# A change to a kernel

A Trainium2 kernel in Tile for eight cores. Each change is traced through the code before it is run; then its result is given, and at the end why.

## The inputs

From the reference program:

~~~python
D_MODEL = 1024
BATCH = 1
SEQ = 1024
DEPTH = 1
A_HEADS = 4
A_HEAD_DIM = 64
A_WIDTH = A_HEADS * A_HEAD_DIM
IDX_HEADS = 4
IDX_DIM = 64
TOPK_MAX = 256
B_GROUPS = 4
B_WIDTH = 256
B_GROUP_DIM = B_WIDTH // B_GROUPS
CHUNK = 128
C_HEADS = 4
C_HEAD_DIM = 32
C_V_DIM = 2 * C_HEAD_DIM
C_WIDTH = C_HEADS * C_V_DIM
N_BRANCH = 3
D_FF = 4 * D_MODEL
Q_BLOCK = 128
EPS = 1e-6
NEG = -1e30
IN_SIZES = (
    A_WIDTH, A_WIDTH, A_WIDTH,
    IDX_HEADS * IDX_DIM, IDX_DIM, IDX_HEADS,
    2 * B_WIDTH,
    C_HEADS * 2 * C_HEAD_DIM,
    C_HEADS * 2 * C_HEAD_DIM,
    C_WIDTH,
    N_BRANCH * D_MODEL,
)
N_IN = sum(IN_SIZES)
kernel_name = "hybrid_dsa_gmlp_diffattn_gated"
_first_inputs = setup_float32
_narrow_inputs = setup_float32
~~~

The reference program's inputs, by name, type and shape, before any split over the cores:

~~~text
x: bfloat16 [1, 1024, 1024]
attn_norm_g: bfloat16 [1, 1024]
w_in: bfloat16 [1, 1024, 5444]
idx_k_norm_g: bfloat16 [1, 64]
idx_k_norm_b: bfloat16 [1, 64]
sgu_norm_g: bfloat16 [1, 256]
sgu_norm_b: bfloat16 [1, 256]
sgu_w_s: bfloat16 [1, 4, 128, 128]
sgu_b_s: bfloat16 [1, 4, 128]
diff_lambda: bfloat16 [1, 4, 32]
diff_subln_g: bfloat16 [1, 64]
w_branch_a: bfloat16 [1, 256, 1024]
w_branch_b: bfloat16 [1, 256, 1024]
w_branch_c: bfloat16 [1, 256, 1024]
w_out: bfloat16 [1, 1024, 1024]
mlp_norm_g: bfloat16 [1, 1024]
w_ff1: bfloat16 [1, 1024, 4096]
w_ff2: bfloat16 [1, 4096, 1024]
final_norm_g: bfloat16 [1024]
~~~

## The kernel

This version passes the check below.

~~~python
import numpy as np
import ml_dtypes
import concourse.bass as bass
import concourse.tile as tile
from concourse import mybir
from concourse.masks import make_identity
F32 = mybir.dt.float32
F16 = mybir.dt.float16
BF = mybir.dt.bfloat16
I16 = mybir.dt.int16
AF = mybir.ActivationFunctionType
OP = mybir.AluOpType
AX = mybir.AxisListType
ALL = [list(range(8))]
EPS = 1e-6
NEGV = -(2.0 ** 100)
UT, UK = 2.0 ** 60, 2.0 ** 80
def input_shard_spec():
    return {"x": (None, ("core_a", "core_b", "hbm"), None)}
def kernel(tc, ins, outs):
    nc = tc.nc
    V, A, G, PE, SY = nc.vector, nc.scalar, nc.gpsimd, nc.tensor, nc.sync
    pos = np.arange(1024)
    cap_t = np.where(pos[None, :] <= pos[:, None], 16256.0, -16256.0)
    cap_d = nc.inline_tensor(cap_t.astype(ml_dtypes.bfloat16), name="cap_tbl")
    p = np.arange(128)
    tri_t = np.concatenate([np.where(p[None, :] <= p[:, None], 0.0, NEGV), np.where(p[None, :] >= p[:, None], 0.0, NEGV)], axis=1)
    tri_d = nc.inline_tensor(tri_t.astype(ml_dtypes.bfloat16), name="tri_tbl")
    from contextlib import ExitStack
    es = ExitStack()
    cp = es.enter_context(tc.tile_pool(name="cp", bufs=1))
    wp = es.enter_context(tc.tile_pool(name="wp", bufs=10))
    sp = es.enter_context(tc.tile_pool(name="sp", bufs=3))
    st = es.enter_context(tc.tile_pool(name="st", bufs=4))
    ps = es.enter_context(tc.psum_pool(name="ps", bufs=2))
    def after(ld, target):
        tc.add_manual_dep(ld.ins, target.ins.name, mybir.DependencyInfo(mybir.DependencyClass.Sync, mybir.DependencyReason.DATA), reason="order of loads")
    w_in = ins["w_in"][0]
    loads = []
    def ld(dst, src):
        i = SY.dma_start(out=dst, in_=src)
        loads.append(i)
        return i
    def throttle(n):
        if len(loads) > n:
            after(loads[-1], loads[-1 - n])
    def wt():
        return wp.tile([128, 8, 512], BF, name="w", tag="w")
    def wcols(t, o, a, b):
        return ld(t[:, :, o:o + b - a], w_in[:, a:b].rearrange("(k p) n -> p k n", p=128))
    xt = cp.tile([128, 1024], BF, name="xt")
    ld(xt[:], ins["x"][0])
    g12 = cp.tile([16, 128], BF, name="g12")
    ld(g12[0:8, :], ins["attn_norm_g"][0].rearrange("(k p) -> k p", p=128))
    ld(g12[8:16, :], ins["mlp_norm_g"][0].rearrange("(k p) -> k p", p=128))
    w_idx = wt()
    wcols(w_idx, 0, 768, 1092)
    kgb = cp.tile([128, 2], BF, name="kgb")
    for i in range(2):
        ld(kgb[64 * i:64 * i + 64, 0:1], ins["idx_k_norm_g"].rearrange("a d -> d a"))
        ld(kgb[64 * i:64 * i + 64, 1:2], ins["idx_k_norm_b"].rearrange("a d -> d a"))
    w_qk = wt()
    wcols(w_qk, 0, 1604, 2116)
    w_cv = wt()
    wcols(w_cv, 0, 2116, 2372)
    pid = SY.partition_id()
    tri = cp.tile([128, 2, 128], BF, name="tri")
    ld(tri[:], tri_d[:].rearrange("p (a b) -> p a b", a=2))
    cap = cp.tile([128, 1024], BF, name="cap")
    ika = cp.tile([128, 8, 128], F16, name="ika")
    cr = cp.tile([128, 8, 128], F16, name="cr")
    yr = cp.tile([128, 8, 64], F16, name="yr")
    kva = cp.tile([128, 8, 520], F16, name="kva")
    es.enter_context(tc.manual_schedule(engines={mybir.EngineType.PE, mybir.EngineType.Activation, mybir.EngineType.DVE, mybir.EngineType.Pool}))
    ecc = ExitStack()
    cc = ecc.enter_context(tc.collective(replica_groups=ALL, shared_outs=[ika[:], cr[:], yr[:], kva[:]], sems=4))
    warm = cp.tile([128, 512], BF, name="warm")
    V.memset(warm[:], 0.5)
    kqT = cp.tile([34, 2, 8, 128], F16, name="kqT")
    G.memset(kqT[32:34, 1, :, :], 256.0)
    mpad = cp.tile([128, 8, 34], F16, name="mpad")
    G.memset(mpad[:], 0.0)
    zt = cp.tile([128, 128], BF, name="zt")
    G.memset(zt[:], 0.0)
    wa0 = st.tile([128, 1], F32, name="wa0")
    A.activation(wa0[:], warm[:, 0:1], AF.Square)
    mhalf = cp.tile([128, 4], F32, name="mhalf")
    G.memset(mhalf[:], -0.5)
    idb = cp.tile([128, 128], BF, name="idb")
    make_identity(nc, idb[:])
    idf = cp.tile([128, 128], F16, name="idf")
    make_identity(nc, idf[:])
    ones = cp.tile([128, 1024], BF, name="ones")
    vaug = cp.tile([128, 8, 65], F16, name="vaug")
    kvm = cp.tile([128, 520], F16, name="kvm")
    def warmup(n, tag="O"):
        pw = ps.tile([128, 512], F32, name="pw", tag=tag)
        for _ in range(n):
            PE.matmul(pw[:], warm[:, 0:128], warm[:], start=True, stop=True)
    warmup(6)
    def rstd_of(ss, n, mul):
        m = st.tile([128, n], F32, name="rs_m", tag=f"rs_m{n}")
        V.tensor_scalar(m[:], ss, mul, EPS, OP.mult, OP.add)
        r = st.tile([128, n], F32, name="rs_r", tag=f"rs_r{n}")
        G.tensor_tensor(r[:], m[:], mhalf[:, 0:n], OP.pow)
        return r
    def rstd_two(s):
        m = st.tile([128, 1], F32, name="rs_m", tag="rs_m1")
        V.tensor_scalar(m[:], s[:, 0:1], s[:, 1:2], EPS, OP.add, OP.add)
        r = st.tile([128, 1], F32, name="rs_r", tag="rs_r1")
        G.tensor_tensor(r[:], m[:], mhalf[:, 0:1], OP.pow)
        return r
    def transpose4(src, ident, dt):
        t = ps.tile([128, 4, 128], dt, name="tp", tag="T")
        for k in range(4):
            PE.transpose(t[:, k, :], src[:, k * 128:(k + 1) * 128], ident[:])
        return t
    def bcast(ap, shape):
        return ap.to_broadcast(shape)
    j1 = sp.tile([128, 1024], BF, name="j1", tag="junk", bufs=1)
    s1 = st.tile([128, 2], F32, name="s1")
    A.activation(j1[:, 0:512], xt[:, 0:512], AF.Square, scale=1.0 / 32, accum_out=s1[:, 0:1])
    V.scalar_tensor_tensor(j1[:, 512:1024], xt[:, 512:1024], 1.0 / 1024, xt[:, 512:1024], OP.mult, OP.mult, accum_out=s1[:, 1:2])
    r1 = rstd_two(s1)
    tg = ps.tile([128, 16], BF, name="tg", tag="T")
    PE.transpose(tg[:], g12[:], idb[0:16, 0:16])
    gT = cp.tile([128, 16], F32, name="gT")
    A.copy(gT[:], tg[:])
    warmup(3)
    xh = cp.tile([128, 1024], F16, name="xh")
    V.tensor_scalar(xh[:], xt[:], r1[:], None, OP.mult)
    hT = cp.tile([128, 8, 128], F16, name="hT")
    th = [ps.tile([128, 5, 128], F16, name="th", tag="T") for _ in range(2)]
    for k in (5, 6, 7):
        PE.transpose(th[1][:, k - 5, :], xh[:, k * 128:(k + 1) * 128], idf[:])
    for k in range(5):
        PE.transpose(th[0][:, k, :], xh[:, k * 128:(k + 1) * 128], idf[:])
    for k in (5, 6, 7):
        A.activation(hT[:, k, :], th[1][:, k - 5, :], AF.Copy, scale=gT[:, k:k + 1])
    for a, b in ((0, 3), (3, 5)):
        V.tensor_tensor(hT[:, a:b, :], th[0][:, a:b, :], bcast(gT[:, a:b].unsqueeze(2), [128, b - a, 128]), OP.mult)
    pik = ps.tile([128, 512], F32, name="pik", tag="O")
    for k in range(8):
        PE.matmul(pik[:, 0:68], hT[:, k, :], w_idx[:, k, 256:324], start=(k == 0), stop=(k == 7))
    bst = st.tile([128, 6], F32, name="bst")
    V.bn_stats(bst[:], pik[:, 0:64])
    mv = st.tile([128, 2], F32, name="mv")
    V.bn_aggr(mv[:], bst[:])
    rk = rstd_of(mv[:, 1:2], 1, 1.0)
    piq = ps.tile([128, 512], F32, name="piq", tag="O")
    for c in range(2):
        for k in range(8):
            PE.matmul(piq[:, c * 128:c * 128 + 128], w_idx[:, k, c * 128:c * 128 + 128], hT[:, k, :], start=(k == 0), stop=(k == 7))
    qiT = cp.tile([128, 2, 128], F16, name="qiT")
    A.activation(qiT[:].rearrange("p c t -> p (c t)"), piq[:, 0:256], AF.Copy, scale=2.0 ** -6)
    kn = sp.tile([128, 2, 64], F16, name="kn", bufs=1)
    V.tensor_scalar(kn[:], bcast(pik[:, 0:64].unsqueeze(1), [128, 2, 64]), mv[:, 0:1], rk[:], OP.subtract, OP.mult)
    tk = ps.tile([128, 128], F16, name="tk", tag="T")
    PE.transpose(tk[:], kn[:].rearrange("p a d -> p (a d)"), idf[:])
    pc = ps.tile([128, 512], F32, name="pc", tag="O")
    for k in range(8):
        PE.matmul(pc[:], hT[:, k, :], w_qk[:, k, :], start=(k == 0), stop=(k == 7))
    ikm = cp.tile([128, 128], F16, name="ikm")
    i_ikm = V.tensor_scalar(ikm[:], tk[:], kgb[:, 0:1], kgb[:, 1:2], OP.mult, OP.add)
    inc = cc.remote_dma_broadcast_einops(ika[:], ikm[:], remote_sem=cc.sems[0], repeat="R p f -> S p R f")
    cc.wait_inc(cc.sems[0], inc, acquire=[ika[:]])
    wi = cp.tile([128, 4], F32, name="wi")
    V.tensor_copy(wi[:], pik[:, 64:68])
    wa_ = st.tile([128, 1], F32, name="wa_")
    V.tensor_reduce(wa_[:], wi[:], AX.X, OP.max, apply_absolute_value=True)
    V.tensor_scalar(wa_[:], wa_[:], 1e-30, None, OP.max)
    wr_ = st.tile([128, 1], F32, name="wr_")
    V.reciprocal(wr_[:], wa_[:])
    V.tensor_scalar(wi[:], wi[:], wr_[:], None, OP.mult)
    dw = cp.tile([128, 4, 128], F16, name="dw")
    for h in range(4):
        i_dw = V.tensor_scalar(dw[:, h, :], idf[:], wi[:, h:h + 1], None, OP.mult)
    pcv = ps.tile([128, 512], F32, name="pcv", tag="T")
    for k in range(8):
        PE.matmul(pcv[:, 0:256], hT[:, k, :], w_cv[:, k, 0:256], start=(k == 0), stop=(k == 7))
    cs = cp.tile([128, 8, 128], F16, name="cs")
    A.copy(cs[:, :, 0:32], pc[:, 0:256].rearrange("p (m d) -> p m d", m=8))
    A.copy(cs[:, :, 32:64], pc[:, 256:512].rearrange("p (m d) -> p m d", m=8))
    for c in range(2):
        i_cs = A.copy(cs[:, c:8:2, 64:128], pcv[:, 0:256].rearrange("p (m d) -> p m d", m=4))
    inc = cc.remote_dma_broadcast_einops(cr[:], cs[:], remote_sem=cc.sems[1], rearrange="R P S F -> S P R F")
    cc.wait_inc(cc.sems[1], inc, acquire=[cr[:]])
    after(ld(cap[:], cap_d[bass.ds(pid * 128, 128), :]), i_ikm)
    vgb = cp.tile([128, 2, 256], BF, name="vgb")
    ld(vgb[:, 0, :], ins["sgu_norm_g"][0].partition_broadcast(128))
    ld(vgb[:, 1, :], ins["sgu_norm_b"][0].partition_broadcast(128))
    bs4 = cp.tile([4, 128], BF, name="bs4")
    ld(bs4[:], ins["sgu_b_s"][0])
    wsg = cp.tile([128, 4, 128], BF, name="wsg")
    ld(wsg[:], ins["sgu_w_s"][0].rearrange("g t s -> t g s"))
    dl = cp.tile([128, 4, 32], BF, name="dl")
    ld(dl[:], ins["diff_lambda"][0].partition_broadcast(128))
    slg = cp.tile([128, 1], BF, name="slg")
    for i in range(2):
        ld(slg[i * 64:(i + 1) * 64, :], ins["diff_subln_g"].rearrange("a d -> d a"))
    w_uv = wt()
    after(ld(w_uv[:, 0:4, :], w_in[0:512, 1092:1604].rearrange("(k p) n -> p k n", p=128)), i_dw)
    uv2 = ld(w_uv[:, 4:8, :], w_in[512:1024, 1092:1604].rearrange("(k p) n -> p k n", p=128))
    w_aq = wt()
    aq_ = wcols(w_aq, 0, 0, 512)
    w_av = wt()
    wcols(w_av, 0, 512, 768)
    throttle(2)
    big = []
    def big_ld(dst, src):
        k = dst.shape[1] // 2
        for i in range(2):
            big.append(ld(dst[:, i * k:i * k + k], src[:, i * k:i * k + k]))
            if len(big) > 3:
                after(big[-1], big[-4])
    def ld_br(nm):
        t = wt()
        v = t[:, 0:4, :].rearrange("p (k n) c -> p k (n c)", k=2)
        big_ld(v, ins[nm][0].rearrange("(k p) n -> p k n", p=128))
        w_br.append(v)
    w_g = []
    w_br = []
    for i in (1, 2, 0):
        if i == 0:
            ld_br("w_branch_b")
        for n in range(2):
            t = wt()
            a = 2372 + 1024 * i + 512 * n
            big_ld(t[:], w_in[:, a:a + 512].rearrange("(k p) n -> p k n", p=128))
            w_g.append(t)
    ld_br("w_branch_c")
    ld_br("w_branch_a")
    w_o = []
    for i in range(2):
        t = wt()
        big_ld(t[:], ins["w_out"][0][:, 512 * i:512 * (i + 1)].rearrange("(k p) n -> p k n", p=128))
        w_o.append(t)
    w1 = []
    for i in range(8):
        t = wt()
        big_ld(t[:], ins["w_ff1"][0][:, 512 * i:512 * (i + 1)].rearrange("(k p) n -> p k n", p=128))
        w1.append(t)
    fg = cp.tile([128, 1024], BF, name="fg")
    after(ld(fg[:], ins["final_norm_g"][:].partition_broadcast(128)), big[-2])
    w2 = []
    for i in range(8):
        t = wt()
        n, q = i // 4, i % 4
        big_ld(t[:], ins["w_ff2"][0][1024 * q:1024 * (q + 1), 512 * n:512 * n + 512].rearrange("(k p) n -> p k n", p=128))
        w2.append(t)
    am2_ = st.tile([128, 2], F32, name="am2_")
    def dots(dst, h, n):
        b0 = 64 * (h % 2)
        PE.matmul(dst, qiT[b0:b0 + 64, h // 2, :], ika[b0:b0 + 64, 4 * n:4 * n + 4, :].rearrange("p r t -> p (r t)"), start=True, stop=True)
    rl = [[sp.tile([128, 2, 512], F16, name="rl", bufs=4) for _ in range(2)] for _ in range(2)]
    def wsum(n):
        psc = ps.tile([128, 512], F32, name="psc", tag="O")
        for h in range(4):
            PE.matmul(psc[:], dw[:, h, :], rl[n][h // 2][:, h % 2, :], start=(h == 0), stop=(h == 3))
        return psc
    pd = [ps.tile([128, 2, 512], F32, name="pd", tag="S") for _ in range(2)]
    for hp in range(2):
        for j in range(2):
            dots(pd[hp][:, j, :], 2 * hp + j, 0)
    pdt = [ps.tile([128, 512], F32, name="pdt", tag="T") for _ in range(2)]
    for j in range(2):
        dots(pdt[j][:], j, 1)
    i_r = A.activation(rl[0][0][:], pd[0][:], AF.Relu)
    after(uv2, i_r)
    after(aq_, i_r)
    V.tensor_scalar(rl[0][1][:], pd[1][:], 0.0, None, OP.max)
    pd3 = ps.tile([128, 2, 512], F32, name="pd", tag="S")
    for j in range(2):
        dots(pd3[:, j, :], 2 + j, 1)
    for j in range(2):
        A.activation(rl[1][0][:, j, :], pdt[j][:], AF.Relu)
    sc0 = wsum(0)
    V.tensor_scalar(rl[1][1][:], pd3[:], 0.0, None, OP.max)
    V.tensor_reduce(am2_[:, 0:1], sc0[:], AX.X, OP.max, apply_absolute_value=True)
    sc1 = wsum(1)
    V.tensor_reduce(am2_[:, 1:2], sc1[:], AX.X, OP.max, apply_absolute_value=True)
    tq = ps.tile([64, 8, 128], F16, name="tq", tag="T")
    for r in range(8):
        PE.transpose(tq[:, r, :], cr[:, r, 0:64], idf[:])
    warmup(4, "T")
    for a in range(0, 8, 4):
        for c in range(2):
            A.copy(kqT[0:32, c, a:a + 4, :], tq[32 * c:32 * c + 32, a:a + 4, :])
    qcT, kcT = kqT[0:32, 0, :, :], kqT[0:32, 1, :, :]
    am = st.tile([128, 1], F32, name="am")
    V.tensor_scalar(am[:], am2_[:, 0:1], am2_[:, 1:2], 1e-30, OP.max, OP.max)
    V.tensor_scalar(am[:], am[:], 1.0 / 16000, None, OP.mult)
    ar = st.tile([128, 1], F32, name="ar")
    V.reciprocal(ar[:], am[:])
    key = cp.tile([128, 1024], I16, name="key")
    for n, sc in ((0, sc0), (1, sc1)):
        V.scalar_tensor_tensor(key[:, 512 * n:512 * n + 512], sc[:], ar[:], cap[:, 512 * n:512 * n + 512], OP.mult, OP.min)
    G.memset(vaug[:, :, 64:65], 1.0)
    G.memset(kvm[:, 256:520], 1.0)
    G.tensor_copy(vaug[:, :, 0:64], cr[:, :, 64:128])
    G.memset(ones[:], 1.0)
    mxc = cp.tile([128, 8], F32, name="mxc")
    Sx = {}
    def c_s(i):
        S = Sx[i] = ps.tile([128, 1024], F32, name="Sc", tag="S")
        for c in range(i // 4 + 1):
            hi = min(4 * c + 4, i + 1)
            diag = hi == i + 1
            PE.matmul(S[:, 512 * c:128 * hi], qcT[:, i, :], kcT[:, 4 * c:hi, :].rearrange("p a b -> p (a b)"), start=True, stop=not diag)
            if diag:
                PE.matmul(S[:, 128 * i:128 * i + 128], idb[:], tri[:, 0, :], start=False, stop=True)
    def c_max(i):
        V.tensor_reduce(mxc[:, i:i + 1], Sx[i][:, 0:128 * (i + 1)], AX.X, OP.max)
    uv = sp.tile([128, 512], F32, name="uv", bufs=1)
    wsT = cp.tile([128, 4, 128], BF, name="wsT")
    bs = cp.tile([128, 4], F32, name="bs")
    pu_ = []
    def b0():
        pu_.append(ps.tile([128, 512], F32, name="puv", tag="O"))
        for k in range(4):
            PE.matmul(pu_[0][:], hT[:, k, :], w_uv[:, k, :], start=(k == 0), stop=False)
    def b1():
        puv = pu_[0]
        for k in range(4, 8):
            PE.matmul(puv[:], hT[:, k, :], w_uv[:, k, :], start=False, stop=(k == 7))
        tw = ps.tile([128, 5, 128], BF, name="tw", tag="T")
        for g in range(4):
            PE.transpose(tw[:, g, :], wsg[:, g, :], idb[:])
        PE.transpose(tw[:, 4, 0:4], bs4[:], idb[0:4, 0:4])
        A.activation(uv[:], puv[:], AF.Gelu_apprx_tanh)
        A.copy(wsT[:], tw[:, 0:4, :])
        A.copy(bs[:], tw[:, 4, 0:4])
        G.affine_select(out=wsT[:], in_=wsT[:], compare_op=OP.is_ge, fill=0.0, base=0, pattern=[[0, 4], [1, 128]], channel_multiplier=-1)
    bst2 = st.tile([128, 6], F32, name="bst2")
    mv2 = st.tile([128, 2], F32, name="mv2")
    rv = st.tile([128, 1], F32, name="rv")
    vt = sp.tile([128, 256], F32, name="vt", bufs=1)
    vnb = sp.tile([128, 256], BF, name="vnb", bufs=1)
    yb = sp.tile([128, 256], BF, name="yb", bufs=1)
    def b3():
        G.tensor_scalar(rv[:], mv2[:, 1:2], EPS, None, OP.add)
        G.tensor_tensor(rv[:], rv[:], mhalf[:, 0:1], OP.pow)
        G.tensor_scalar(vt[:], uv[:, 256:512], mv2[:, 0:1], rv[:], OP.subtract, OP.mult)
        G.tensor_tensor(vt[:], vt[:], vgb[:, 0, :], OP.mult)
        G.tensor_tensor(vnb[:], vt[:], vgb[:, 1, :], OP.add)
    def b4():
        psg = ps.tile([128, 512], F32, name="psg", tag="O")
        for g in range(4):
            PE.matmul(psg[:, g * 64:g * 64 + 64], wsT[:, g, :], vnb[:, g * 64:g * 64 + 64], start=(g == 0), stop=(g == 3))
        for g in range(4):
            A.activation(vt[:, g * 64:g * 64 + 64], psg[:, g * 64:g * 64 + 64], AF.Identity, bias=bs[:, g:g + 1])
        G.tensor_tensor(yb[:], vt[:], uv[:, 0:256], OP.mult)
    def mnc0():
        V.tensor_scalar(mpad[:, :, 32:33], mxc[:].unsqueeze(2), -1.0 / 256, None, OP.mult)
    def mnc1():
        V.scalar_tensor_tensor(mpad[:, :, 33:34], mxc[:].unsqueeze(2), -1.0 / 256, mpad[:, :, 32:33], OP.mult, OP.subtract)
    def c_row():
        for a in range(0, 8, 4):
            tm = ps.tile([128, 4, 128], F32, name="tm", tag="T")
            for i in range(a, a + 4):
                PE.matmul(tm[0:34, i - a, :], mpad[:, i, :], idf[:], start=True, stop=True)
            A.copy(kqT[32:34, 0, a:a + 4, :], tm[32:34, :, :])
    ys = cp.tile([128, 8, 64], F16, name="ys")
    po_ = {}
    def c_st(i):
        S = ps.tile([128, 8, 128], F32, name="ScT", tag="S")
        for j in range(i + 1):
            PE.matmul(S[:, j, :], kqT[:, 1, j, :], kqT[:, 0, i, :], start=True, stop=(j != i))
        PE.matmul(S[:, i, :], idb[:], tri[:, 1, :], start=False, stop=True)
        pT = sp.tile([128, 8, 128], F16, name="pT", bufs=3)
        A.activation(pT[:, 0:i + 1, :], S[:, 0:i + 1, :], AF.Exp, scale=32 ** -0.5)
        return pT
    def c_pv(i, pT):
        if i % 4 == 0:
            po_[i // 4] = ps.tile([128, 4, 65], F32, name="poc", tag="T")
        for j in range(i + 1):
            PE.matmul(po_[i // 4][:, i % 4, :], pT[:, j, :], vaug[:, j, :], start=(j == 0), stop=(j == i))
    def c_norm(g):
        rc4 = st.tile([128, 4, 1], F32, name="rc4")
        V.reciprocal(rc4[:], po_[g][:, :, 64:65])
        V.tensor_tensor(ys[:, 4 * g:4 * g + 4, :], po_[g][:, :, 0:64], bcast(rc4[:], [128, 4, 64]), OP.mult)
    incs = {}
    def c_back():
        incs["y"] = cc.remote_dma_broadcast_einops(yr[:], ys[:], remote_sem=cc.sems[2], rearrange="R P S F -> S P R F")
    def c_back_wait():
        cc.wait_inc(cc.sems[2], incs["y"], acquire=[yr[:]])
    qT = cp.tile([128, 256], F16, name="qT")
    pk_ = []
    def a_k(cs_):
        if not pk_:
            pk_.append(ps.tile([128, 512], F32, name="pk", tag="O"))
        for c in cs_:
            for k in range(8):
                PE.matmul(pk_[0][:, c * 128:c * 128 + 128], w_aq[:, k, c * 128:c * 128 + 128], hT[:, k, :], start=(k == 0), stop=(k == 7))
    def a_v():
        pv = ps.tile([128, 512], F32, name="pv", tag="O")
        for k in range(8):
            PE.matmul(pv[:, 0:256], hT[:, k, :], w_av[:, k, 0:256], start=(k == 0), stop=(k == 7))
        A.copy(kvm[:, 0:256], pk_[0][:, 256:512])
        A.copy(kvm[:, 256:516].rearrange("p (h d) -> p h d", h=4)[:, :, 0:64], pv[:, 0:256].rearrange("p (h d) -> p h d", h=4))
        A.copy(qT[:], pk_[0][:, 0:256])
        incs["a"] = cc.remote_dma_broadcast_einops(kva[:], kvm[:], remote_sem=cc.sems[3], repeat="R p f -> S p R f")
    nlam = cp.tile([128, 1], F32, name="nlam")
    slf = cp.tile([128, 1], F32, name="slf")
    le = st.tile([128, 2], F32, name="le")
    ls = st.tile([128, 2], F32, name="ls")
    lt_ = st.tile([128, 2, 32], F32, name="lt_", bufs=1)
    def lam0():
        V.tensor_tensor(lt_[:], dl[:, 0:4:2, :], dl[:, 1:4:2, :], OP.mult)
    def lam1():
        V.tensor_reduce(ls[:], lt_[:], AX.X, OP.add)
    def lam_exp():
        A.activation(le[:], ls[:], AF.Exp)
    def lam2():
        V.tensor_scalar(nlam[:], le[:, 1:2], le[:, 0:1], -0.2, OP.subtract, OP.add)
    yc = cp.tile([128, 4, 64], F32, name="yc")
    ycn = sp.tile([128, 4, 64], F16, name="ycn", bufs=1)
    def yc1():
        G.tensor_scalar(slf[:], slg[:], 0.8, None, OP.mult)
        G.tensor_scalar(yc[:], yr[:, 1:8:2, :], nlam[:], None, OP.mult)
        G.tensor_tensor(yc[:], yc[:], yr[:, 0:8:2, :], OP.add)
    yss = st.tile([128, 4], F32, name="yss")
    def yc2():
        ysq = sp.tile([128, 4, 64], F32, name="ysq", bufs=1)
        for h in range(4):
            A.activation(ysq[:, h, :], yc[:, h, :], AF.Square, scale=0.125, accum_out=yss[:, h:h + 1])
    def yc3():
        ry = st.tile([128, 4], F32, name="ry")
        G.tensor_scalar(ry[:], yss[:], EPS, None, OP.add)
        G.tensor_tensor(ry[:], ry[:], mhalf[:], OP.pow)
        G.tensor_tensor(ycn[:], yc[:], bcast(ry[:].unsqueeze(2), [128, 4, 64]), OP.mult)
    gt = cp.tile([128, 3, 1024], F16, name="gt")
    pg_ = {}
    def gate(i, n, ks=range(8)):
        if ks[0] == 0:
            pg_[0] = ps.tile([128, 512], F32, name="pg", tag="O")
        pg = pg_[0]
        for k in ks:
            PE.matmul(pg[:], hT[:, k, :], w_g[2 * i + n][:, k, :], start=(k == 0), stop=(k == 7))
        if ks[-1] == 7:
            A.activation(gt[:, i, n * 512:n * 512 + 512], pg[:], AF.Tanh, scale=0.5)
    pbs_, mgs = {}, {}
    yT_ = {}
    def branch_t(j, tag):
        y, dt, idn = ((yb[:], BF, idb), (ycn[:].rearrange("p h d -> p (h d)"), F16, idf))[j]
        ty = ps.tile([128, 2, 128], dt, name="ty", tag=tag)
        for k in range(2):
            PE.transpose(ty[:, k, :], y[:, k * 128:k * 128 + 128], idn[:])
        yT = yT_[j] = sp.tile([128, 2, 128], dt, name=f"yT{j}", bufs=1)
        if j == 1:
            A.activation(yT[:], ty[:], AF.Copy, scale=slf[:])
        else:
            A.copy(yT[:], ty[:])
        pbs_[j] = sp.tile([128, 1024], F16, name="pbs", bufs=2)
    def branch_m(j, n):
        sl = slice(n * 512, n * 512 + 512)
        pb = ps.tile([128, 512], F32, name="pb", tag="O")
        for k in range(2):
            PE.matmul(pb[:], yT_[j][:, k, :], w_br[j][:, k, sl], start=(k == 0), stop=(k == 1))
        A.copy(pbs_[j][:, sl], pb[:])
    def branch(j):
        branch_t(j, "O")
        branch_m(j, 0)
        branch_m(j, 1)
    def tmul(j):
        t = mgs[j] = sp.tile([128, 1024], F16, name="mg", bufs=2)
        G.tensor_tensor(t[:], gt[:, j, :], pbs_[j][:], OP.mult)
    cand = cp.tile([128, 1], F32, name="cand")
    V.memset(cand[:], 0.0)
    cmp = sp.tile([128, 1024], BF, name="cmp", tag="junk", bufs=1)
    def bisect(b, f1=None, f2=None):
        cnt = st.tile([128, 1], F32, name="cnt")
        V.tensor_scalar(cmp[:], key[:], cand[:], 0.0, OP.is_ge, OP.add, accum_out=cnt[:])
        if f1 is not None:
            f1()
        d = st.tile([128, 1], F32, name="d")
        if b > 0:
            V.tensor_scalar(d[:], cnt[:], 255.5, 0.5, OP.is_ge, OP.subtract)
        else:
            V.tensor_scalar(d[:], cnt[:], 255.5, 1.0, OP.is_ge, OP.subtract)
        if f2 is not None:
            f2()
        if b > 0:
            V.scalar_tensor_tensor(cand[:], d[:], float(2 ** b), cand[:], OP.mult, OP.add)
        else:
            V.tensor_tensor(cand[:], d[:], cand[:], OP.add)
    pts = {}
    def cstep(i):
        pts[i] = c_st(i)
        if i > 0:
            c_pv(i - 1, pts[i - 1])
    def cm(i):
        return lambda: c_max(i)
    def seq(*fs):
        def f():
            for g in fs:
                g()
        return f
    lo, hi = range(4), range(4, 8)
    c_s(0)
    c_s(1)
    b0()
    bisect(14, seq(cm(0), lam0), seq(cm(1), lam1))
    c_s(2)
    c_s(3)
    b1()
    lam_exp()
    bisect(13, cm(2), cm(3))
    c_s(4)
    c_s(5)
    a_k((2, 3))
    bisect(12, cm(4), cm(5))
    c_s(6)
    c_s(7)
    a_k((0, 1))
    a_v()
    bisect(11, cm(6), cm(7))
    warmup(2)
    bisect(10, mnc0, mnc1)
    c_row()
    bisect(9, lambda: V.bn_stats(bst2[:], uv[:, 256:512]), lambda: V.bn_aggr(mv2[:], bst2[:]))
    b3()
    cstep(0)
    gate(0, 0, lo)
    cstep(1)
    bisect(8, lam2, None)
    cstep(2)
    gate(0, 0, hi)
    bisect(7)
    cstep(3)
    bisect(6)
    cstep(4)
    b4()
    warmup(1)
    bisect(5)
    cstep(5)
    gate(0, 1, lo)
    bisect(4, lambda: c_norm(0))
    cstep(6)
    bisect(3)
    cstep(7)
    gate(0, 1, hi)
    c_pv(7, pts[7])
    branch(0)
    bisect(2)
    bisect(1)
    c_norm(1)
    c_back()
    c_back_wait()
    cc.wait_inc(cc.sems[3], incs["a"], acquire=[kva[:]])
    ecc.close()
    bisect(0)
    V.tensor_scalar(cand[:], cand[:], -16100.0, None, OP.max)
    nbias = st.tile([128, 1], F32, name="nbias")
    V.tensor_scalar(nbias[:], cand[:], -1.0, -0.5, OP.mult, OP.add)
    eqn = cp.tile([128, 1024], BF, name="eqn")
    V.tensor_scalar(eqn[:], key[:], cand[:], -UT, OP.is_equal, OP.mult)
    cbig = st.tile([128, 1], F32, name="cbig")
    V.tensor_scalar(cbig[:], cand[:], -UK, None, OP.mult)
    sg = st.tile([128, 1], F32, name="sg")
    sgj = sp.tile([128, 1024], BF, name="sgj", tag="junk", bufs=1)
    A.activation(sgj[:], key[:], AF.Sign, bias=nbias[:], accum_out=sg[:])
    kd = cp.tile([128, 1024], BF, name="kd")
    A.activation(kd[:], key[:], AF.Identity, bias=cbig[:], scale=UK)
    cum = sp.tile([128, 1024], F32, name="cum", tag="sm", bufs=2)
    V.tensor_tensor_scan(cum[:], ones[:], eqn[:], 0.0, OP.mult, OP.add)
    needn = st.tile([128, 1], F32, name="needn")
    V.tensor_scalar(needn[:], sg[:], 0.5 * UT, 255.5 * UT, OP.mult, OP.add)
    ex = cp.tile([128, 1024], BF, name="ex")
    V.scalar_tensor_tensor(ex[:], cum[:], needn[:], kd[:], OP.subtract, OP.add)
    V.tensor_scalar(ex[:], ex[:], 0.0, None, OP.min)
    def a_s(h):
        ch, b0 = h // 2, 64 * (h % 2)
        S = ps.tile([128, 1024], F32, name="Sa", tag="S")
        for n in range(2):
            PE.matmul(S[:, n * 512:n * 512 + 512], qT[b0:b0 + 64, ch * 128:ch * 128 + 128], kva[b0:b0 + 64, 4 * n:4 * n + 4, ch * 128:ch * 128 + 128], start=True, stop=True)
        return S
    gate(1, 0)
    Ss = [a_s(0), a_s(1)]
    yc1()
    yc2()
    gate(1, 1)
    yc3()
    tmul(0)
    gate(2, 0)
    def a_max(h):
        sm = sp.tile([128, 1024], F32, name="sm", tag="sm", bufs=2)
        mn = st.tile([128, 1], F32, name="mn")
        V.tensor_tensor_reduce(sm[:], Ss[h][:], ex[:], -0.125, 3.0e38, OP.add, OP.min, mn[:])
        pa = sp.tile([128, 1024], F16, name="pa", tag="rl", bufs=4)
        A.activation(pa[:], sm[:], AF.Exp, bias=mn[:], scale=-1.0)
        return pa
    def a_t(pa, engs):
        pT = sp.tile([128, 8, 128], F16, name="pT", bufs=3)
        for i in range(2):
            t = transpose4(pa[:, 512 * i:512 * i + 512], idf, F16)
            if engs[i] is A:
                A.copy(pT[:, 4 * i:4 * i + 4, :], t[:])
            else:
                V.tensor_copy(pT[:, 4 * i:4 * i + 4, :], t[:])
        return pT
    def a_pv(h, pT):
        for j in range(8):
            PE.matmul(oa[:, h, :], pT[:, j, :], kva[:, j, 256 + 65 * h:256 + 65 * h + 65], start=(j == 0), stop=(j == 7))
    pas = [a_max(0), a_max(1)]
    Ss.append(a_s(2))
    branch_t(1, "T")
    pas.append(a_max(2))
    oa = ps.tile([128, 4, 65], F32, name="oa", tag="O")
    pT0 = a_t(pas[0], (A, V))
    Ss.append(a_s(3))
    pas.append(a_max(3))
    branch_m(1, 0)
    a_pv(0, pT0)
    pT1 = a_t(pas[1], (A, V))
    branch_m(1, 1)
    tmul(1)
    a_pv(1, pT1)
    pT2 = a_t(pas[2], (V, V))
    a_pv(2, pT2)
    pT3 = a_t(pas[3], (A, V))
    t2 = [ps.tile([128, 512], F32, name="tmg", tag="S") for _ in range(2)]
    for n in range(2):
        PE.matmul(t2[n][:], zt[:], warm[:], start=True, stop=False)
        for src in (pbs_[0], pbs_[1], mgs[0]):
            for j in range(4):
                q = slice((4 * n + j) * 128, (4 * n + j) * 128 + 128)
                PE.matmul(t2[n][:, j * 128:j * 128 + 128], src[:, q], idf[:], start=False, stop=False)
    a_pv(3, pT3)
    gate(2, 1, lo)
    ra = st.tile([128, 4, 1], F32, name="ra")
    V.reciprocal(ra[:], oa[:, :, 64:65])
    ya = sp.tile([128, 4, 64], F16, name="ya", bufs=1)
    V.tensor_tensor(ya[:], oa[:, :, 0:64], bcast(ra[:], [128, 4, 64]), OP.mult)
    ty = ps.tile([128, 2, 128], F16, name="ty", tag="T")
    for k in range(2):
        PE.transpose(ty[:, k, :], ya[:].rearrange("p h d -> p (h d)")[:, k * 128:k * 128 + 128], idf[:])
    gate(2, 1, hi)
    yaT = sp.tile([128, 2, 128], F16, name="yaT", bufs=1)
    V.tensor_copy(yaT[:], ty[:])
    mT = cp.tile([128, 8, 128], BF, name="mT")
    mga = sp.tile([128, 1024], BF, name="mga", bufs=1)
    pbs2 = []
    for n in range(2):
        pb = ps.tile([128, 512], F32, name="pb", tag="T")
        for k in range(2):
            PE.matmul(pb[:], yaT[:, k, :], w_br[2][:, k, n * 512:n * 512 + 512], start=(k == 0), stop=(k == 1))
        pbs2.append(pb)
    for n in range(2):
        for j in range(4):
            q = slice((4 * n + j) * 128, (4 * n + j) * 128 + 128)
            PE.matmul(t2[n][:, j * 128:j * 128 + 128], mgs[1][:, q], idf[:], start=False, stop=False)
    for n in range(2):
        sl = slice(n * 512, n * 512 + 512)
        V.scalar_tensor_tensor(mga[:, sl], gt[:, 2, sl], 1.0, pbs2[n][:], OP.add, OP.mult)
        for j in range(4):
            q = slice((4 * n + j) * 128, (4 * n + j) * 128 + 128)
            PE.matmul(t2[n][:, j * 128:j * 128 + 128], mga[:, q], idb[:], start=False, stop=(j == 3))
        A.copy(mT[:, 4 * n:4 * n + 4, :], t2[n][:].rearrange("p (a b) -> p a b", a=4))
    x1b = sp.tile([128, 1024], BF, name="x1b", tag="junk", bufs=1)
    x1 = cp.tile([128, 1024], F32, name="x1")
    h2T = cp.tile([128, 8, 128], BF, name="h2T")
    po = [ps.tile([128, 512], F32, name="po", tag="O") for _ in range(2)]
    def w_out(n, ks):
        for k in ks:
            PE.matmul(po[n][:], mT[:, k, :], w_o[n][:, k, :], start=(k == 0), stop=(k == 7))
    def x1_of(n):
        sl = slice(n * 512, n * 512 + 512)
        V.scalar_tensor_tensor(x1b[:, sl], po[n][:], 0.5, xt[:, sl], OP.mult, OP.add)
    def h2_of(n):
        t = [ps.tile([128, 2, 128], BF, name="tp", tag="T") for _ in range(2)]
        for k in (2, 3, 0, 1):
            PE.transpose(t[k // 2][:, k % 2, :], x1b[:, (4 * n + k) * 128:(4 * n + k + 1) * 128], idb[:])
        for k in range(2, 4):
            A.activation(h2T[:, 4 * n + k, :], t[1][:, k - 2, :], AF.Copy, scale=gT[:, 8 + 4 * n + k:9 + 4 * n + k])
        V.tensor_tensor(h2T[:, 4 * n:4 * n + 2, :], t[0][:], bcast(gT[:, 8 + 4 * n:10 + 4 * n].unsqueeze(2), [128, 2, 128]), OP.mult)
    pf0 = ps.tile([128, 4, 128], F32, name="pf", tag="S")
    def ff1_first(ks):
        for k in ks:
            for j in range(4):
                PE.matmul(pf0[:, j, :], w1[0][:, k, j * 128:j * 128 + 128], h2T[:, k, :], start=False, stop=(k == 7 and j == 3))
    w_out(0, range(8))
    x1_of(0)
    w_out(1, lo)
    h2_of(0)
    w_out(1, hi)
    x1_of(1)
    PE.matmul(pf0[:].rearrange("p a b -> p (a b)"), zt[:], warm[:], start=True, stop=False)
    ff1_first(lo)
    h2_of(1)
    ff1_first(hi)
    aT = cp.tile([128, 32, 128], BF, name="aT")
    s2 = st.tile([128, 2], F32, name="s2")
    rq = st.tile([128, 1], F32, name="rq")
    def norm2():
        j2 = sp.tile([128, 1024], BF, name="j2", tag="mg", bufs=2)
        for n in range(2):
            sl = slice(n * 512, n * 512 + 512)
            V.scalar_tensor_tensor(x1[:, sl], po[n][:], 0.5, xt[:, sl], OP.mult, OP.add)
            A.activation(j2[:, sl], x1[:, sl], AF.Square, scale=1.0 / 32, accum_out=s2[:, n:n + 1])
        ss2 = st.tile([128, 1], F32, name="ss2")
        V.tensor_scalar(ss2[:], s2[:, 0:1], s2[:, 1:2], EPS, OP.add, OP.add)
        V.reciprocal(rq[:], ss2[:])
    for f in range(8):
        pf = pf0 if f == 0 else ps.tile([128, 4, 128], F32, name="pf", tag="S")
        for j in range(4) if f else ():
            for k in range(8):
                PE.matmul(pf[:, j, :], w1[f][:, k, j * 128:j * 128 + 128], h2T[:, k, :], start=(k == 0), stop=(k == 7))
        rr = sp.tile([128, 4, 128], BF, name="rr", bufs=2)
        A.activation(rr[:], pf[:], AF.Relu)
        V.tensor_tensor(aT[:, 4 * f:4 * f + 4, :], rr[:], rr[:], OP.mult)
        if f == 1:
            norm2()
    pieces = ((0, 512), (512, 768), (768, 1024))
    x2 = sp.tile([128, 1024], F32, name="x2", tag="sm", bufs=2)
    s3 = st.tile([128, 3], F32, name="s3")
    j3 = sp.tile([128, 1024], BF, name="j3", tag="junk", bufs=1)
    ob = cp.tile([128, 1024], BF, name="ob")
    r8 = cp.tile([128, 8], F32, name="r8")
    ogs = [wt(), wt()]
    dsts = [ogs[0][:], ogs[1][:, :, 0:256], ogs[1][:, :, 256:512]]
    ecc = ExitStack()
    cc = ecc.enter_context(tc.collective(replica_groups=ALL, shared_outs=[o[:] for o in ogs] + [r8[:]], sems=4))
    incs = []
    for c, (a, b) in enumerate(pieces):
        n = a // 512
        py = ps.tile([128, 512], F32, name="py", tag="O")
        for q in range(32):
            PE.matmul(py[:, 0:b - a], aT[:, q, :], w2[4 * n + q // 8][:, q % 8, a - 512 * n:b - 512 * n], start=(q == 0), stop=(q == 31))
        V.scalar_tensor_tensor(x2[:, a:b], py[:, 0:b - a], rq[:], x1[:, a:b], OP.mult, OP.add)
        A.activation(j3[:, a:b], x2[:, a:b], AF.Square, scale=1.0 / 32, accum_out=s3[:, c:c + 1])
        V.tensor_tensor(ob[:, a:b], x2[:, a:b], fg[:, a:b], OP.mult)
        incs.append(cc.remote_dma_broadcast_einops(dsts[c], ob[:, a:b], remote_sem=cc.sems[c], repeat="R p f -> S p R f"))
        if c == 1:
            s3a = st.tile([128, 1], F32, name="s3a")
            V.tensor_scalar(s3a[:], s3[:, 0:1], s3[:, 1:2], EPS, OP.add, OP.add)
    r3 = st.tile([128, 1], F32, name="r3")
    m3 = st.tile([128, 1], F32, name="m3")
    V.tensor_tensor(m3[:], s3a[:], s3[:, 2:3], OP.add)
    G.tensor_tensor(r3[:], m3[:], mhalf[:, 0:1], OP.pow)
    incs.append(cc.remote_dma_broadcast_einops(r8[:].unsqueeze(2), r3[:], remote_sem=cc.sems[3], repeat="R p f -> S p R f"))
    for c in range(3):
        cc.wait_inc(cc.sems[c], incs[c], acquire=[dsts[c]])
    cc.wait_inc(cc.sems[3], incs[3], acquire=[r8[:]])
    ecc.close()
    of = [wt(), wt()]
    ov = [o[:].rearrange("p (r h) c -> p r (h c)", r=4) for o in of]
    out_r = outs[0][0].rearrange("(r p) f -> p r f", p=128)
    for r in range(8):
        for n in range(2):
            o = ov[r // 4][:, r % 4, 512 * n:512 * n + 512]
            if r in (3, 6):
                A.activation(o, ogs[n][:, r, :], AF.Copy, scale=r8[:, r:r + 1])
            else:
                V.tensor_scalar(o, ogs[n][:, r, :], r8[:, r:r + 1], None, OP.mult)
        SY.dma_start(out=out_r[:, r, :], in_=ov[r // 4][:, r % 4, :])
    es.close()
~~~

## The check

Each version is built for the chip and then run in the instruction-level simulator with its race detector on. The run must end, and the outputs must be finite and agree with the reference within bounds. A version can fail by a data race, a semaphore race, a deadlock, NaN or inf, wrong values, a read of memory that it has not written, or a refusal by the build. The simulator fills memory that was never written with NaN and refuses most reads of bytes that still belong to an earlier tile. Tile gives a tile its slot at its first write; tiles of one tag take their slots in the order in which the code first writes them, while other ready work may be reordered; a deadlock over slots is found when the kernel is built.

## Change 1, to the kernel above

~~~diff
--- before.py
+++ after.py
@@ -71,9 +71,13 @@
     cr = cp.tile([128, 8, 128], F16, name="cr")
     yr = cp.tile([128, 8, 64], F16, name="yr")
     kva = cp.tile([128, 8, 520], F16, name="kva")
+    hTa = [wp.tile([128, 8, 4, 128], F16, name="w", tag="w") for _ in range(2)]
+    gs = wp.tile([128, 8, 384], F16, name="w", tag="w")
+    gt = cp.tile([128, 8, 384], F16, name="gt")
+    gtf = gt[:].rearrange("p r c -> p (r c)")
     es.enter_context(tc.manual_schedule(engines={mybir.EngineType.PE, mybir.EngineType.Activation, mybir.EngineType.DVE, mybir.EngineType.Pool}))
     ecc = ExitStack()
-    cc = ecc.enter_context(tc.collective(replica_groups=ALL, shared_outs=[ika[:], cr[:], yr[:], kva[:]], sems=4))
+    cc = ecc.enter_context(tc.collective(replica_groups=ALL, shared_outs=[ika[:], cr[:], yr[:], kva[:], hTa[0][:], hTa[1][:], gt[:]], sems=7))
     warm = cp.tile([128, 512], BF, name="warm")
     V.memset(warm[:], 0.5)
     kqT = cp.tile([34, 2, 8, 128], F16, name="kqT")
@@ -82,6 +86,7 @@
     G.memset(mpad[:], 0.0)
     zt = cp.tile([128, 128], BF, name="zt")
     G.memset(zt[:], 0.0)
+    G.memset(gs[:, 0, 0:2], 0.0)
     wa0 = st.tile([128, 1], F32, name="wa0")
     A.activation(wa0[:], warm[:, 0:1], AF.Square)
     mhalf = cp.tile([128, 4], F32, name="mhalf")
@@ -206,6 +211,9 @@
     w_av = wt()
     wcols(w_av, 0, 512, 768)
     throttle(2)
+    w_gs = wt()
+    ld(w_gs[:, :, 0:384], w_in[:, bass.ds(pid * 384 + 2372, 384)].rearrange("(k p) n -> p k n", p=128))
+    throttle(2)
     big = []
     def big_ld(dst, src):
         k = dst.shape[1] // 2
@@ -218,16 +226,8 @@
         v = t[:, 0:4, :].rearrange("p (k n) c -> p k (n c)", k=2)
         big_ld(v, ins[nm][0].rearrange("(k p) n -> p k n", p=128))
         w_br.append(v)
-    w_g = []
     w_br = []
-    for i in (1, 2, 0):
-        if i == 0:
-            ld_br("w_branch_b")
-        for n in range(2):
-            t = wt()
-            a = 2372 + 1024 * i + 512 * n
-            big_ld(t[:], w_in[:, a:a + 512].rearrange("(k p) n -> p k n", p=128))
-            w_g.append(t)
+    ld_br("w_branch_b")
     ld_br("w_branch_c")
     ld_br("w_branch_a")
     w_o = []
@@ -296,6 +296,9 @@
     for n, sc in ((0, sc0), (1, sc1)):
         V.scalar_tensor_tensor(key[:, 512 * n:512 * n + 512], sc[:], ar[:], cap[:, 512 * n:512 * n + 512], OP.mult, OP.min)
     G.memset(vaug[:, :, 64:65], 1.0)
+    for i in range(2):
+        inc = cc.remote_dma_broadcast_einops(hTa[i][:].rearrange("p r a b -> p r (a b)"), hT[:, 4 * i:4 * i + 4, :].rearrange("p a b -> p (a b)"), remote_sem=cc.sems[4 + i], repeat="R p f -> S p R f")
+        cc.wait_inc(cc.sems[4 + i], inc, acquire=[hTa[i][:]])
     G.memset(kvm[:, 256:520], 1.0)
     G.tensor_copy(vaug[:, :, 0:64], cr[:, :, 64:128])
     G.memset(ones[:], 1.0)
@@ -429,16 +432,17 @@
         G.tensor_scalar(ry[:], yss[:], EPS, None, OP.add)
         G.tensor_tensor(ry[:], ry[:], mhalf[:], OP.pow)
         G.tensor_tensor(ycn[:], yc[:], bcast(ry[:].unsqueeze(2), [128, 4, 64]), OP.mult)
-    gt = cp.tile([128, 3, 1024], F16, name="gt")
     pg_ = {}
-    def gate(i, n, ks=range(8)):
+    def gate(r, ks=range(8)):
         if ks[0] == 0:
             pg_[0] = ps.tile([128, 512], F32, name="pg", tag="O")
-        pg = pg_[0]
         for k in ks:
-            PE.matmul(pg[:], hT[:, k, :], w_g[2 * i + n][:, k, :], start=(k == 0), stop=(k == 7))
+            PE.matmul(pg_[0][:, 0:384], hTa[k // 4][:, r, k % 4, :], w_gs[:, k, 0:384], start=(k == 0), stop=(k == 7))
         if ks[-1] == 7:
-            A.activation(gt[:, i, n * 512:n * 512 + 512], pg[:], AF.Tanh, scale=0.5)
+            A.activation(gs[:, r, :], pg_[0][:, 0:384], AF.Tanh, scale=0.5)
+    def gates_back():
+        incs["g"] = cc.remote_dma_broadcast_einops(gt[:], gs[:], remote_sem=cc.sems[6], rearrange="R P S F -> S P R F")
+        cc.wait_inc(cc.sems[6], incs["g"], acquire=[gt[:]])
     pbs_, mgs = {}, {}
     yT_ = {}
     def branch_t(j, tag):
@@ -464,7 +468,7 @@
         branch_m(j, 1)
     def tmul(j):
         t = mgs[j] = sp.tile([128, 1024], F16, name="mg", bufs=2)
-        G.tensor_tensor(t[:], gt[:, j, :], pbs_[j][:], OP.mult)
+        G.tensor_tensor(t[:], gtf[:, 1024 * (j + 1):1024 * (j + 2)], pbs_[j][:], OP.mult)
     cand = cp.tile([128, 1], F32, name="cand")
     V.memset(cand[:], 0.0)
     cmp = sp.tile([128, 1024], BF, name="cmp", tag="junk", bufs=1)
@@ -521,11 +525,11 @@
     bisect(9, lambda: V.bn_stats(bst2[:], uv[:, 256:512]), lambda: V.bn_aggr(mv2[:], bst2[:]))
     b3()
     cstep(0)
-    gate(0, 0, lo)
+    gate(0, lo)
     cstep(1)
     bisect(8, lam2, None)
     cstep(2)
-    gate(0, 0, hi)
+    gate(0, hi)
     bisect(7)
     cstep(3)
     bisect(6)
@@ -534,22 +538,20 @@
     warmup(1)
     bisect(5)
     cstep(5)
-    gate(0, 1, lo)
+    gate(1, lo)
     bisect(4, lambda: c_norm(0))
     cstep(6)
     bisect(3)
     cstep(7)
-    gate(0, 1, hi)
+    gate(1, hi)
     c_pv(7, pts[7])
     branch(0)
     bisect(2)
     bisect(1)
-    c_norm(1)
+    bisect(0, lambda: c_norm(1))
     c_back()
     c_back_wait()
     cc.wait_inc(cc.sems[3], incs["a"], acquire=[kva[:]])
-    ecc.close()
-    bisect(0)
     V.tensor_scalar(cand[:], cand[:], -16100.0, None, OP.max)
     nbias = st.tile([128, 1], F32, name="nbias")
     V.tensor_scalar(nbias[:], cand[:], -1.0, -0.5, OP.mult, OP.add)
@@ -575,14 +577,13 @@
         for n in range(2):
             PE.matmul(S[:, n * 512:n * 512 + 512], qT[b0:b0 + 64, ch * 128:ch * 128 + 128], kva[b0:b0 + 64, 4 * n:4 * n + 4, ch * 128:ch * 128 + 128], start=True, stop=True)
         return S
-    gate(1, 0)
+    gate(2)
+    gate(3)
     Ss = [a_s(0), a_s(1)]
     yc1()
+    gate(4)
     yc2()
-    gate(1, 1)
     yc3()
-    tmul(0)
-    gate(2, 0)
     def a_max(h):
         sm = sp.tile([128, 1024], F32, name="sm", tag="sm", bufs=2)
         mn = st.tile([128, 1], F32, name="mn")
@@ -602,32 +603,38 @@
     def a_pv(h, pT):
         for j in range(8):
             PE.matmul(oa[:, h, :], pT[:, j, :], kva[:, j, 256 + 65 * h:256 + 65 * h + 65], start=(j == 0), stop=(j == 7))
+    gate(5)
     pas = [a_max(0), a_max(1)]
+    gate(6)
     Ss.append(a_s(2))
     branch_t(1, "T")
     pas.append(a_max(2))
+    gate(7)
+    gates_back()
+    ecc.close()
+    tmul(0)
     oa = ps.tile([128, 4, 65], F32, name="oa", tag="O")
     pT0 = a_t(pas[0], (A, V))
     Ss.append(a_s(3))
     pas.append(a_max(3))
-    branch_m(1, 0)
     a_pv(0, pT0)
     pT1 = a_t(pas[1], (A, V))
+    a_pv(1, pT1)
+    branch_m(1, 0)
+    pT2 = a_t(pas[2], (V, V))
     branch_m(1, 1)
     tmul(1)
-    a_pv(1, pT1)
-    pT2 = a_t(pas[2], (V, V))
     a_pv(2, pT2)
     pT3 = a_t(pas[3], (A, V))
     t2 = [ps.tile([128, 512], F32, name="tmg", tag="S") for _ in range(2)]
     for n in range(2):
         PE.matmul(t2[n][:], zt[:], warm[:], start=True, stop=False)
-        for src in (pbs_[0], pbs_[1], mgs[0]):
+        for src in (pbs_[0], pbs_[1]):
             for j in range(4):
                 q = slice((4 * n + j) * 128, (4 * n + j) * 128 + 128)
                 PE.matmul(t2[n][:, j * 128:j * 128 + 128], src[:, q], idf[:], start=False, stop=False)
     a_pv(3, pT3)
-    gate(2, 1, lo)
+    warmup(4)
     ra = st.tile([128, 4, 1], F32, name="ra")
     V.reciprocal(ra[:], oa[:, :, 64:65])
     ya = sp.tile([128, 4, 64], F16, name="ya", bufs=1)
@@ -635,7 +642,7 @@
     ty = ps.tile([128, 2, 128], F16, name="ty", tag="T")
     for k in range(2):
         PE.transpose(ty[:, k, :], ya[:].rearrange("p h d -> p (h d)")[:, k * 128:k * 128 + 128], idf[:])
-    gate(2, 1, hi)
+    warmup(1)
     yaT = sp.tile([128, 2, 128], F16, name="yaT", bufs=1)
     V.tensor_copy(yaT[:], ty[:])
     mT = cp.tile([128, 8, 128], BF, name="mT")
@@ -647,12 +654,13 @@
             PE.matmul(pb[:], yaT[:, k, :], w_br[2][:, k, n * 512:n * 512 + 512], start=(k == 0), stop=(k == 1))
         pbs2.append(pb)
     for n in range(2):
-        for j in range(4):
-            q = slice((4 * n + j) * 128, (4 * n + j) * 128 + 128)
-            PE.matmul(t2[n][:, j * 128:j * 128 + 128], mgs[1][:, q], idf[:], start=False, stop=False)
+        for src in (mgs[0], mgs[1]):
+            for j in range(4):
+                q = slice((4 * n + j) * 128, (4 * n + j) * 128 + 128)
+                PE.matmul(t2[n][:, j * 128:j * 128 + 128], src[:, q], idf[:], start=False, stop=False)
     for n in range(2):
         sl = slice(n * 512, n * 512 + 512)
-        V.scalar_tensor_tensor(mga[:, sl], gt[:, 2, sl], 1.0, pbs2[n][:], OP.add, OP.mult)
+        V.scalar_tensor_tensor(mga[:, sl], gtf[:, sl], 1.0, pbs2[n][:], OP.add, OP.mult)
         for j in range(4):
             q = slice((4 * n + j) * 128, (4 * n + j) * 128 + 128)
             PE.matmul(t2[n][:, j * 128:j * 128 + 128], mga[:, q], idb[:], start=False, stop=(j == 3))
~~~

### Trace

1. The diff, hunk by hunk.
 - Declarations: `hTa` (two F16 `[128, 8, 4, 128]`) and `gs` (F16 `[128, 8, 384]`) join tag "w" of `wp`. `gt` becomes F16 `[128, 8, 384]` in `cp`, with flat view `gtf`. `shared_outs` grows by three and `sems` goes from 4 to 7.
 - A memset of `gs[:, 0, 0:2]` is added.
 - A load of `w_gs` is added at a column that depends on `pid`.
 - The six `w_g` loads go, and `w_branch_b` loads first.
 - Two broadcasts of `hT` use `sems[4]` and `sems[5]`.
 - `gate(r)` and `gates_back` are new, the latter on `sems[6]`.
 - `tmul` and `mga` read `gtf`.
 - Calls are reordered. `bisect(0)` absorbs `c_norm(1)`, `ecc.close()` moves later, `mgs[0]` joins `t2` later, and some gates become `warmup`.

2. Who owns which gate column? `pid * 384 + 2372` with 384 columns gives 2372..2755 on core 0, 3524..3907 on core 3 and 5060..5443 on core 7. `N_IN` is 768+256+64+4+512+256+256+256+3072 = 5444, so the last slice ends exactly at the edge. The slices cover all 3072 columns once. The row is 8·384 with k outermost, as in `wcols`, and `w_gs` holds 512 columns per k, so 0:384 fits.

3. The first exchange. `hT` half i is `[128, 4, 128]`, flattened to `[128, 512]`; the destination `hTa[i]` is viewed as `[128, 8, 512]`. This has the form of `ika[:]` from `ikm[:]` with the same `repeat`. Slot r of `hTa[i]` therefore holds rank r's k = 4i..4i+3. `gate(r)` reads `hTa[k // 4][:, r, k % 4, :]`: k=0 gives hTa[0] index 0, k=5 gives hTa[1] index 1, k=7 gives index 3. The contraction is over the same rows as `w_gs[:, k, :]`, and the output is 128 tokens by 384 columns, 1536 B, inside one 2 KiB bank. F16 stationary with BF moving is the pairing that `b0` also uses.

4. The return. `gs[:, r, :]` holds rank r's tokens. `rearrange="R P S F -> S P R F"` is the string used for `cs` to `cr`, where the source's second axis picks the receiver and `cr[:, r, :]` comes from sender r. So `gt[p, r, c]` is the own-token gate at column 384r+c, and `gtf` is in global order 0..3071. The removed code stored branches in order (1, 2, 0), so old `gt[:, 0]` was branch 1. `tmul(0)` now takes 1024:2048 (branch 1), `tmul(1)` takes 2048:3072, and `mga` takes 0:1024. These match. `w_br` is still b, c, a, so indices 0, 1, 2 keep their meaning.

5. Do the "w" slots deadlock? Each slot is 8·512·2 = 8192 B. `hTa` is 8·4·128·2 = 8192 B and `gs` is 6144 B, so the tag does not grow. `gt` was 3·1024·2 = 6144 B and is still 6144 B. First writes in code order: w_idx, w_qk, w_cv, the two `hTa` at collective entry, `gs` at its memset, then w_uv, w_aq, w_av, w_gs: exactly ten of `bufs=10`.
 If the entry did not take slots for `hTa`, their first writes would follow every load up to `w2` in code order, and a cycle would follow. The entry's body is not printed. The passing program hands rotating `ogs` tiles to the same `shared_outs`, which shows that pool tiles are accepted there, but its broadcasts follow at once, so this does not settle the timing. Destinations must exist on all cores before remote writes, which speaks for entry; this remains a residual doubt.

6. The eleventh tile, `w_branch_b`, needs w_idx, released after `piq`. Branches c and a take w_qk and w_cv. The two `w_o` and `w1[0]` take w_uv, w_aq and w_av, free after `b1` and `a_v`. `w1[1]` to `w1[7]` need slots from `w_branch_b` (after `branch(0)`), from hTa, gs and w_gs (after `gate(7)` and the return), and from branches c and a (after `branch_m(1, 1)` and the matmuls that read `yaT`). None of those releases waits on `w1`. At the end eight `w2` and two `ogs` fill ten, with all `w1` used by then.

7. `gs` is the first send source in a rotating slot; ikm, cs, ys, kvm and ob sit in `cp`. Could a `w1` load overwrite it while it is being sent? The broadcast names `gs[:]` as input, so the release of that tile depends on all its accessors. Whether that reaches send completion is decided in code not printed; no line shows the dependency missing.

8. Semaphores. Indices 0..6 fit `sems=7`; each has one send and one wait. `ecc.close()` now follows `gates_back()`, so all seven waits precede it. Sends precede waits on every core symmetrically, so the two `hTa` rounds and the gate round cannot wait in a ring. `incs` is still the dict at that point; the list is made later.

9. PSUM tag "O", two slots. Between `gate(0, lo)` and its `hi` half only S and T tiles are written; the same holds for `gate(1)`. Gates 2 to 7 alternate, each freed by its Tanh. Then `oa` is first written in `a_pv(0)` and holds one slot until `ya`. The other passes through `pb`, `pb` and `pw`; each `pb` is freed by its `A.copy`, issued on Activation before anything that needs the later tile. `po` follows after `oa` is read.

10. Engine order around the gates. PE: gates 2, 3, a_s(0), a_s(1), gates 4, 5, 6, a_s(2), `branch_t(1)`, gate 7. a_s(2) waits for Vector's `a_max(0)` read of its S slot, which does not depend on PE work behind it. Activation's exps come after Tanh 5, and `sm2` waits for exp 0, ahead of Tanh 7. Pool: `yc3` waits for `yc2`, then `tmul(0)` waits for the return. `tmul(1)` waits for `branch_m(1, 1)`, issued before it on PE. No ring.

11. `t2`: the `zt` matmul clears the bits with `start=True`, and everything else uses `start=False`. Per the Trainium skill's PSUM page, a matmul without the first flag adds where the bit is set; the zero matmul sets every column. The terms pbs0, pbs1, mgs0, mgs1 and mga all appear once. "mg" has two slots, for mgs0 and mgs1; `j2` comes after their reads.

12. `bisect(0, lambda: c_norm(1))` puts the norm after `c_pv(7, ...)` and before `c_back()`, so `ys` is complete when sent. The final `cand` update still precedes the clamp. `gs[:, 0, 0:2]` is zeroed on Pool, then rewritten by gate 0's Tanh, a tracked write after write; all eight rows are written before the send.

13. Weighing: the mapping, counts and queues close. The riskiest new access is the remote write to the pooled `hTa`; it rests on `shared_outs=[... hTa[0][:], hTa[1][:], gt[:]]` standing before any later "w" load, with the ten-slot count matching that. A slot deadlock is the main alternative, and a race on `gs` the lesser one. The forecast is that the version passes.

Verdict before the run: it passes the check (chance of passing: 77 in 100).

### Result

The version passed the check.

## Why change 1 passed

A near version deadlocked:

~~~text
concourse.bass_interp.DeadlockException: Deadlock detected!
Tile w_333 (needed by I-334, InstDMACopy from kernel.py::41) is waiting for a slot of tag 'w' (without tag= or offset=, a tile's tag is its name) of pool 'wp' (bufs=10); all of that tag's slots are held by w_134, w_135, w_310, w_312, w_315, w_318, w_321, w_324, w_327, w_330.
If the tiles on a line above must be live at the same time, raise bufs= for their tag or give some of them another tag.
Core 0, ins I-337, InstDMACopy from kernel.py::41 deadlocked waiting for instruction I-334, InstDMACopy from kernel.py::41 to start in instruction I-337
[cut]
~~~

From that version to this one:

~~~diff
--- before.py
+++ after.py
@@ -73,4 +73,5 @@
     kva = cp.tile([128, 8, 520], F16, name="kva")
     hTa = [wp.tile([128, 8, 4, 128], F16, name="w", tag="w") for _ in range(2)]
+    gs = wp.tile([128, 8, 384], F16, name="w", tag="w")
     gt = cp.tile([128, 8, 384], F16, name="gt")
     gtf = gt[:].rearrange("p r c -> p (r c)")
@@ -86,4 +87,5 @@
     zt = cp.tile([128, 128], BF, name="zt")
     G.memset(zt[:], 0.0)
+    G.memset(gs[:, 0, 0:2], 0.0)
     wa0 = st.tile([128, 1], F32, name="wa0")
     A.activation(wa0[:], warm[:, 0:1], AF.Square)
@@ -431,5 +433,4 @@
         G.tensor_tensor(ry[:], ry[:], mhalf[:], OP.pow)
         G.tensor_tensor(ycn[:], yc[:], bcast(ry[:].unsqueeze(2), [128, 4, 64]), OP.mult)
-    gs = wp.tile([128, 8, 384], F16, name="w", tag="w")
     pg_ = {}
     def gate(r, ks=range(8)):
~~~

The easiest place to break is the ten slots of tag "w". The rule, from the statement of the check, is that a tile takes its slot at its first write, and tiles of one tag are first written in code order. `G.memset(gs[:, 0, 0:2], 0.0)` makes that write before `w_uv` is loaded, so `gs` is among the first ten tiles: w_idx, w_qk, w_cv, two `hTa`, `gs`, w_uv, w_aq, w_av, w_gs.

The near version lacks that line and declares `gs` later; its first write is then gate 0's Tanh, behind every `w1` and `w2` load in code order. Its message fits this count (which tile is which is inferred from the numbering): w_134 and w_135 are `hTa`, w_310 is w_gs, w_312, w_315 and w_318 the branches, w_321 and w_324 `w_o`, w_327 and w_330 the first two `w1`. That is ten, and w_333, the third `w1`, waits. `branch(0)` would free a slot, but it comes after gate 0 on the PE queue and its copies come after gate 0's Tanh on the Activation queue. That Tanh needs the slot of `gs`, which is behind w_333. Tile finds this while building, so nothing reaches a chip.

The trace in hindsight. The forecast was right. Step 5 decided it by listing `gs` "at its memset" among the first ten tiles; step 6 added that no early release waits on `w1`. The trace did not say what the memset prevents, but its count is the true one: three early weights, two `hTa`, `gs` and four more loads make ten.

Step 9 leaves out a tile, without harm: `warmup(4)` and `warmup(1)` each take a `pw`. The second follows on the PE queue the transposes that read `ya`, so `oa` has been read by then, and "`pb`, `pb` and `pw`" is right for the time that `oa` holds its slot.

Step 5's doubt about when `hTa` gets its slots is settled for these runs: the pass, and the low numbers w_134 and w_135 among the holders, fit early slots. Step 7's list of send sources leaves out `hT`, in `cp`, and `r3`, in `st` with `bufs=4`; `r3` is the only tile of its tag, so `gs` is still the first source whose slot another tile takes over. The step rested on left-out lines about release after a send; the simulator reported no race, which settles nothing about the chip.

To carry over. When a change adds a compute-written tile to a tag shared with streamed loads, find its first write in code order. If it comes after a load that finds every slot of the tag held, and those slots can be freed only by work that needs that tile or stands behind such work on the queue of an engine whose order is fixed, as by `manual_schedule` here, the build deadlocks; an early write, even a tiny memset, claims the slot first.
